# Pool's per-expert copies of weight pieces from staging into the ring: the waits and semaphore counts of the mixture-of-experts loop

A Trainium2 kernel in raw Bass, reviewed for correctness before it was run.

## The reference

~~~python
import math
import jax
import jax.numpy as jnp
from jax import lax
import numpy as np
D_MODEL = 1024
BATCH = 1
SEQ = 256
DEPTH = 1
CTX_LEN = 256
GRID_W = 64
GDN_HEADS = 8
GDN_DK = 64
GDN_DV = 64
SSD_HEADS = 8
SSD_HEADDIM = 64
SSD_GROUPS = 2
SSD_STATE = 128
CONV_W = 5
CHUNK = 64
N_EXPERTS = 32
TOP_K = 4
D_EXPERT = 1024
SWIGLU_LIMIT = 7.0
SWIGLU_ALPHA = 1.702
MOE_BLOCK = 256
EPS = 1e-6
GDN_QK = GDN_HEADS * GDN_DK
GDN_V = GDN_HEADS * GDN_DV
GDN_CONV_CH = 2 * GDN_QK + GDN_V
GDN_COLS = GDN_CONV_CH + GDN_V + 4 * GDN_HEADS
SSD_INNER = SSD_HEADS * SSD_HEADDIM
SSD_BC = SSD_GROUPS * SSD_STATE
SSD_CONV_CH = SSD_INNER + 2 * SSD_BC
SSD_COLS = SSD_CONV_CH + SSD_INNER + 2 * SSD_HEADS
IN_COLS = GDN_COLS + SSD_COLS
D_MIX = GDN_V + SSD_INNER
kernel_name = "hybrid_gdn_ssd_moe_diffusion_layer"
def rms_norm(x, w):
    xf = x.astype(jnp.float32)
    y = xf * lax.rsqrt(jnp.mean(xf * xf, axis=-1, keepdims=True) + EPS)
    return (y * w.astype(jnp.float32)).astype(x.dtype)
def l2norm(t):
    return t * lax.rsqrt(jnp.sum(t * t, axis=-1, keepdims=True) + EPS)
def modulate(x, w, shift, scale):
    return rms_norm(x, w) * (1 + scale) + shift
def dwconv(x, w):
    ch = x.shape[-1]
    return lax.conv_general_dilated(
        x, w[:, None, :].astype(x.dtype), window_strides=(1,),
        padding=[(CONV_W // 2, CONV_W // 2)],
        dimension_numbers=('NWC', 'WIO', 'NWC'), feature_group_count=ch)
def gdn_scan(k, v, beta, g, s0, q):
    Bn, H, T, dk = k.shape
    dv = v.shape[-1]
    nc = T // CHUNK
    ck = lambda t: t.reshape(t.shape[:2] + (nc, CHUNK) + t.shape[3:])
    k, v, beta, g = ck(k), ck(v), ck(beta), ck(g)
    G = jnp.cumsum(g, axis=-1)
    idx = jnp.arange(CHUNK)
    rel = G[..., :, None] - G[..., None, :]
    kb = k * beta[..., None]
    strict = idx[:, None] > idx[None, :]
    lmat = jnp.einsum('bhncd,bhnsd->bhncs', kb, k) * jnp.exp(jnp.where(strict, rel, -jnp.inf))
    mmat = lmat + jnp.eye(CHUNK, dtype=lmat.dtype)
    rhs = jnp.concatenate([v * beta[..., None], kb * jnp.exp(G)[..., None]], axis=-1)
    sol = lax.linalg.triangular_solve(mmat, rhs, left_side=True, lower=True, unit_diagonal=True)
    U, W = sol[..., :dv], sol[..., dv:]
    g_last = G[..., -1]
    k_dec = k * jnp.exp(g_last[..., None] - G)[..., None]
    if s0 is None:
        s0 = jnp.zeros((Bn, H, dk, dv), jnp.float32)
    collect = q is not None
    def step(S, inp):
        w_c, u_c, kd_c, gl_c = inp
        v_new = u_c - jnp.einsum('bhcd,bhde->bhce', w_c, S)
        s_next = S * jnp.exp(gl_c)[..., None, None] + jnp.einsum('bhcd,bhce->bhde', kd_c, v_new)
        return s_next, ((S, v_new) if collect else None)
    mv = lambda t: jnp.moveaxis(t, 2, 0)
    s_fin, ys = lax.scan(step, s0, (mv(W), mv(U), mv(k_dec), mv(g_last)))
    if not collect:
        return None, s_fin
    s_starts = jnp.moveaxis(ys[0], 0, 2)
    v_new = jnp.moveaxis(ys[1], 0, 2)
    q = ck(q)
    incl = idx[:, None] >= idx[None, :]
    attn = jnp.einsum('bhncd,bhnsd->bhncs', q, k) * jnp.exp(jnp.where(incl, rel, -jnp.inf))
    o = (jnp.einsum('bhncd,bhnde->bhnce', q * jnp.exp(G)[..., None], s_starts)
         + jnp.einsum('bhncs,bhnse->bhnce', attn, v_new))
    return o.reshape(Bn, H, T, dv), s_fin
def gdn_group(u, conv_w, A_log, dt_bias, norm_w, init, with_out):
    Bn, T, _ = u.shape
    H = GDN_HEADS
    qkv = jax.nn.silu(dwconv(u[..., :GDN_CONV_CH], conv_w)).astype(jnp.float32)
    heads = lambda t, d: t.reshape(Bn, T, H, d).transpose(0, 2, 1, 3)
    k = l2norm(heads(qkv[..., GDN_QK:2 * GDN_QK], GDN_DK))
    v = heads(qkv[..., 2 * GDN_QK:], GDN_DV)
    q = (l2norm(heads(qkv[..., :GDN_QK], GDN_DK)) * GDN_DK ** -0.5) if with_out else None
    ba = u[..., GDN_CONV_CH + GDN_V:].astype(jnp.float32).reshape(Bn, T, 4, H).transpose(2, 0, 3, 1)
    beta = jax.nn.sigmoid(ba[:2])
    g = -jnp.exp(A_log)[:, None, :, None] * jax.nn.softplus(ba[2:] + dt_bias[:, None, :, None])
    s0f, s0b = (None, None) if init is None else init
    flip = lambda t: None if t is None else jnp.flip(t, axis=2)
    o_f, s_f = gdn_scan(k, v, beta[0], g[0], s0f, q)
    o_b, s_b = gdn_scan(flip(k), flip(v), flip(beta[1]), flip(g[1]), s0b, flip(q))
    if not with_out:
        return None, (s_f, s_b)
    z = heads(u[..., GDN_CONV_CH:GDN_CONV_CH + GDN_V].astype(jnp.float32), GDN_DV)
    o = rms_norm(o_f + flip(o_b), norm_w) * jax.nn.silu(z)
    return o.transpose(0, 2, 1, 3).reshape(Bn, T, GDN_V).astype(u.dtype), (s_f, s_b)
def ssd_scan(x, bm, dt, A, s0, cm):
    Bn, G, Hg, T, P = x.shape
    N = bm.shape[-1]
    nc = T // CHUNK
    x = x.reshape(Bn, G, Hg, nc, CHUNK, P)
    bm = bm.reshape(Bn, G, nc, CHUNK, N)
    dt = dt.reshape(Bn, G, Hg, nc, CHUNK)
    acum = jnp.cumsum(dt * A[:, :, None, None], axis=-1)
    a_last = acum[..., -1]
    s_chunk = jnp.einsum('bgnsk,bghns,bghnsp->bghnkp', bm, jnp.exp(a_last[..., None] - acum) * dt, x)
    if s0 is None:
        s0 = jnp.zeros((Bn, G, Hg, N, P), jnp.float32)
    collect = cm is not None
    def step(s, inp):
        sc, al = inp
        return s * jnp.exp(al)[..., None, None] + sc, (s if collect else None)
    s_fin, s_starts = lax.scan(step, s0, (jnp.moveaxis(s_chunk, 3, 0), jnp.moveaxis(a_last, 3, 0)))
    if not collect:
        return None, s_fin
    s_starts = jnp.moveaxis(s_starts, 0, 3)
    cm = cm.reshape(Bn, G, nc, CHUNK, N)
    idx = jnp.arange(CHUNK)
    incl = idx[:, None] >= idx[None, :]
    seg = jnp.exp(jnp.where(incl, acum[..., :, None] - acum[..., None, :], -jnp.inf)) * dt[..., None, :]
    cb = jnp.einsum('bgnck,bgnsk->bgncs', cm, bm)
    y = (jnp.einsum('bgncs,bghncs,bghnsp->bghncp', cb, seg, x)
         + jnp.einsum('bgnck,bghnkp->bghncp', cm, s_starts) * jnp.exp(acum)[..., None])
    return y.reshape(Bn, G, Hg, T, P), s_fin
def ssd_group(u, conv_w, conv_b, A_log, dt_bias, D_skip, norm_w, init, with_out):
    Bn, T, _ = u.shape
    G, Hg, P, N = SSD_GROUPS, SSD_HEADS // SSD_GROUPS, SSD_HEADDIM, SSD_STATE
    xbc = jax.nn.silu(dwconv(u[..., :SSD_CONV_CH], conv_w) + conv_b).astype(jnp.float32)
    xh = xbc[..., :SSD_INNER].reshape(Bn, T, G, Hg, P).transpose(0, 2, 3, 1, 4)
    bm = xbc[..., SSD_INNER:SSD_INNER + SSD_BC].reshape(Bn, T, G, N).transpose(0, 2, 1, 3)
    cm = xbc[..., SSD_INNER + SSD_BC:].reshape(Bn, T, G, N).transpose(0, 2, 1, 3) if with_out else None
    dt_raw = u[..., SSD_CONV_CH + SSD_INNER:].astype(jnp.float32).reshape(Bn, T, 2, G, Hg).transpose(2, 0, 3, 4, 1)
    dt = jax.nn.softplus(dt_raw + dt_bias.reshape(2, 1, G, Hg, 1))
    A = -jnp.exp(A_log).reshape(2, G, Hg)
    s0f, s0b = (None, None) if init is None else init
    fx = lambda t: jnp.flip(t, axis=3)
    fb = lambda t: None if t is None else jnp.flip(t, axis=2)
    y_f, s_f = ssd_scan(xh, bm, dt[0], A[0], s0f, cm)
    y_b, s_b = ssd_scan(fx(xh), fb(bm), fx(dt[1]), A[1], s0b, fb(cm))
    if not with_out:
        return None, (s_f, s_b)
    y = y_f + fx(y_b) + D_skip.reshape(G, Hg, 1, 1) * xh
    y = y.transpose(0, 3, 1, 2, 4).reshape(Bn, T, G, Hg * P)
    z = jax.nn.silu(u[..., SSD_CONV_CH:SSD_CONV_CH + SSD_INNER].astype(jnp.float32)).reshape(Bn, T, G, Hg * P)
    y = rms_norm(y * z, norm_w.reshape(G, Hg * P))
    return y.reshape(Bn, T, SSD_INNER).astype(u.dtype), (s_f, s_b)
def moe(h, w_router, b_router, w_gate, b_gate, w_up, b_up, w_down, b_down):
    lead = h.shape[:-1]
    t = h.reshape(-1, D_MODEL)
    n_tok = t.shape[0]
    logits = t.astype(jnp.float32) @ w_router.astype(jnp.float32) + b_router.astype(jnp.float32)
    top_v, top_e = lax.top_k(logits, TOP_K)
    gates = jax.nn.softmax(top_v, axis=-1)
    n_assign = n_tok * TOP_K
    e_flat = top_e.reshape(-1)
    tok_flat = jnp.arange(n_assign, dtype=jnp.int32) // TOP_K
    order = jnp.argsort(e_flat)
    e_sorted = e_flat[order]
    counts = jnp.bincount(e_flat, length=N_EXPERTS)
    padded = (counts + MOE_BLOCK - 1) // MOE_BLOCK * MOE_BLOCK
    pad_end = jnp.cumsum(padded)
    pad_start = pad_end - padded
    grp_start = jnp.cumsum(counts) - counts
    dest = pad_start[e_sorted] + jnp.arange(n_assign) - grp_start[e_sorted]
    n_blocks = -(-n_assign // MOE_BLOCK) + N_EXPERTS
    cap = n_blocks * MOE_BLOCK
    row_tok = jnp.zeros((cap,), jnp.int32).at[dest].set(tok_flat[order])
    row_gate = jnp.zeros((cap,), jnp.float32).at[dest].set(gates.reshape(-1)[order])
    block_e = jnp.minimum(jnp.searchsorted(pad_end, jnp.arange(n_blocks) * MOE_BLOCK, side='right'), N_EXPERTS - 1)
    def block_step(out, inp):
        toks, gw, e = inp
        xb = t[toks]
        a = jnp.minimum(xb @ w_gate[e] + b_gate[e], SWIGLU_LIMIT)
        b = jnp.clip(xb @ w_up[e] + b_up[e], -SWIGLU_LIMIT, SWIGLU_LIMIT)
        hid = a * jax.nn.sigmoid(SWIGLU_ALPHA * a) * (b + 1)
        y = hid @ w_down[e] + b_down[e]
        return out.at[toks].add((y * gw[:, None]).astype(out.dtype)), None
    out, _ = lax.scan(block_step, jnp.zeros_like(t),
                      (row_tok.reshape(n_blocks, MOE_BLOCK), row_gate.reshape(n_blocks, MOE_BLOCK), block_e))
    return out.reshape(lead + (D_MODEL,))
def setup_inputs(seed: int = 0) -> dict:
    key = jax.random.key(seed)
    ks = jax.random.split(key, 32)
    f32 = jnp.float32
    L, D, H = DEPTH, D_MODEL, GDN_HEADS
    nrm = lambda k, shape, s: jax.random.normal(k, shape, f32) * s
    gain = lambda k, shape: 1.0 + 0.05 * jax.random.normal(k, shape, f32)
    def dt_bias(k, shape):
        dt = jnp.exp(jax.random.uniform(k, shape, f32, math.log(1e-3), math.log(1e-1)))
        return dt + jnp.log(-jnp.expm1(-dt))
    return {
        "x": nrm(ks[0], (BATCH, SEQ, D), 1.0),
        "c": nrm(ks[1], (BATCH, D), 1.0),
        "ctx": nrm(ks[2], (BATCH, CTX_LEN, D), 1.0),
        "c_ctx": nrm(ks[3], (D,), 1.0),
        "w_ada": nrm(ks[4], (L, D, 6 * D), 0.5 * D ** -0.5),
        "b_ada": nrm(ks[5], (L, 6 * D), 0.02),
        "norm_pre_mix": gain(ks[6], (L, D)),
        "norm_post_mix": gain(ks[7], (L, D)),
        "norm_pre_ffn": gain(ks[8], (L, D)),
        "norm_post_ffn": gain(ks[9], (L, D)),
        "w_in": nrm(ks[10], (L, D, IN_COLS), D ** -0.5),
        "gdn_conv_w": nrm(ks[11], (L, CONV_W, GDN_CONV_CH), CONV_W ** -0.5),
        "gdn_A_log": jnp.log(jax.random.uniform(ks[12], (L, 2, H), f32, 1.0, 16.0)),
        "gdn_dt_bias": dt_bias(ks[13], (L, 2, H)),
        "gdn_norm_w": gain(ks[14], (L, GDN_DV)),
        "ssd_conv_w": nrm(ks[15], (L, CONV_W, SSD_CONV_CH), CONV_W ** -0.5),
        "ssd_conv_b": nrm(ks[16], (L, SSD_CONV_CH), 0.02),
        "ssd_A_log": jnp.log(jax.random.uniform(ks[17], (L, 2, SSD_HEADS), f32, 1.0, 16.0)),
        "ssd_dt_bias": dt_bias(ks[18], (L, 2, SSD_HEADS)),
        "ssd_D": gain(ks[19], (L, SSD_HEADS)),
        "ssd_norm_w": gain(ks[20], (L, SSD_INNER)),
        "w_out": nrm(ks[21], (L, D_MIX, D), D_MIX ** -0.5),
        "w_router": nrm(ks[22], (L, D, N_EXPERTS), D ** -0.5),
        "b_router": nrm(ks[23], (L, N_EXPERTS), 0.01),
        "w_gate": nrm(ks[24], (L, N_EXPERTS, D, D_EXPERT), D ** -0.5),
        "b_gate": nrm(ks[25], (L, N_EXPERTS, D_EXPERT), 0.02),
        "w_up": nrm(ks[26], (L, N_EXPERTS, D, D_EXPERT), D ** -0.5),
        "b_up": nrm(ks[27], (L, N_EXPERTS, D_EXPERT), 0.02),
        "w_down": nrm(ks[28], (L, N_EXPERTS, D_EXPERT, D), D_EXPERT ** -0.5),
        "b_down": nrm(ks[29], (L, N_EXPERTS, D), 0.02),
    }
def reference(x, c, ctx, c_ctx, w_ada, b_ada, norm_pre_mix, norm_post_mix, norm_pre_ffn, norm_post_ffn,
              w_in, gdn_conv_w, gdn_A_log, gdn_dt_bias, gdn_norm_w, ssd_conv_w, ssd_conv_b, ssd_A_log,
              ssd_dt_bias, ssd_D, ssd_norm_w, w_out, w_router, b_router, w_gate, b_gate, w_up, b_up,
              w_down, b_down):
    Bn, n_lat, _ = x.shape
    rows = n_lat // GRID_W
    to_col = lambda t: t.reshape(Bn, rows, GRID_W, -1).transpose(0, 2, 1, 3).reshape(Bn, n_lat, -1)
    from_col = lambda t: t.reshape(Bn, GRID_W, rows, -1).transpose(0, 2, 1, 3).reshape(Bn, n_lat, -1)
    xc = ctx
    for l in range(DEPTH):
        last = l == DEPTH - 1
        mod = (jax.nn.silu(c) @ w_ada[l] + b_ada[l])[:, None, :]
        mod_c = jax.nn.silu(c_ctx) @ w_ada[l] + b_ada[l]
        sh1, sc1, g1, sh2, sc2, g2 = jnp.split(mod, 6, axis=-1)
        csh1, csc1, cg1, csh2, csc2, cg2 = jnp.split(mod_c, 6, axis=-1)
        gdn_p = (gdn_conv_w[l], gdn_A_log[l], gdn_dt_bias[l], gdn_norm_w[l])
        ssd_p = (ssd_conv_w[l], ssd_conv_b[l], ssd_A_log[l], ssd_dt_bias[l], ssd_D[l], ssd_norm_w[l])
        uc = modulate(xc, norm_pre_mix[l], csh1, csc1) @ w_in[l]
        gdn_c, gdn_state = gdn_group(uc[..., :GDN_COLS], *gdn_p, None, not last)
        ssd_c, ssd_state = ssd_group(uc[..., GDN_COLS:], *ssd_p, None, not last)
        u = modulate(x, norm_pre_mix[l], sh1, sc1) @ w_in[l]
        gdn_o, _ = gdn_group(u[..., :GDN_COLS], *gdn_p, gdn_state, True)
        ssd_o, _ = ssd_group(to_col(u[..., GDN_COLS:]), *ssd_p, ssd_state, True)
        m = jnp.concatenate([gdn_o, from_col(ssd_o)], axis=-1) @ w_out[l]
        x = x + g1 * rms_norm(m, norm_post_mix[l])
        f = moe(modulate(x, norm_pre_ffn[l], sh2, sc2), w_router[l], b_router[l], w_gate[l], b_gate[l],
                w_up[l], b_up[l], w_down[l], b_down[l])
        x = x + g2 * rms_norm(f, norm_post_ffn[l])
        if not last:
            mc = jnp.concatenate([gdn_c, ssd_c], axis=-1) @ w_out[l]
            xc = xc + cg1 * rms_norm(mc, norm_post_mix[l])
            fc = moe(modulate(xc, norm_pre_ffn[l], csh2, csc2), w_router[l], b_router[l], w_gate[l], b_gate[l],
                     w_up[l], b_up[l], w_down[l], b_down[l])
            xc = xc + cg2 * rms_norm(fc, norm_post_ffn[l])
    return x
_drawn_inputs = setup_inputs
def setup_inputs(seed=0):
    import zlib
    import numpy as np
    out = dict(_drawn_inputs(seed))
    spreads = {}
    factors = {'norm_post_ffn': 3.794,
     'gdn_norm_w': 4.224,
     'ssd_conv_b': 4.276,
     'ssd_D': 5.197,
     'ssd_norm_w': 3.864,
     'b_router': 4.253,
     'b_gate': 8.0,
     'b_up': 8.0,
     'b_down': 8.0}
    for name, (base, spread) in spreads.items():
        noise = np.random.default_rng([zlib.crc32(name.encode()), seed]).standard_normal(out[name].shape)
        drawn = base * np.exp(spread * noise) if base else spread * noise
        out[name] = jnp.asarray(drawn.astype(out[name].dtype))
    for name, factor in factors.items():
        out[name] = (out[name] * factor).astype(out[name].dtype)
    return out
~~~

## The kernel before

This version passed the check below.

Parts that the change does not touch are left out, as marked.

~~~python
from contextlib import ExitStack
import concourse.bass as bass
from concourse import mybir
F32 = mybir.dt.float32
BF16 = mybir.dt.bfloat16
I32 = mybir.dt.int32
ALU = mybir.AluOpType
ACT = mybir.ActivationFunctionType
AX = mybir.AxisListType
P = 128
D = 1024
KT = D // P
CTX = SEQ = 256
ROWS, GRID_W = 4, 64
H = 8
C = 64
NT = 4
EPS = 1e-6
E_N, TOP_K = 32, 4
SLOT = 64
MAX_MORE = SEQ * TOP_K // SLOT - 1
BLOCKS = 48
HALF_E = E_N // 2
LIMIT, ALPHA = 7.0, 1.702
BIG = 1e30
ARENA = 53093
LEVELS = (2, 4, 8, 16, 32)
PIECES = 6
AHEAD = 3
CHUNK_W = 1024
FM = ([("k", i, True) for i in range(4)] + [("q", i, False) for i in range(4)]
      + [("v", i, True) for i in range(4)] + [("xs", i, True) for i in range(4)]
      + [("b", i, True) for i in range(2)] + [("c", i, False) for i in range(2)])
NFM = len(FM)
NKQ = 8
TURNED = []
# ... lines 37 to 41 left out
ADA_AT = 1
SOLVE_AT = 11
CONSTS = {}
# ... lines 45 to 54 left out
NCONST = _const_layout()
NFIRST = CONSTS["tri"][0]
# ... lines 57 to 140 left out
AT = lay_out_sbuf()
def layer_program(nc, book, x, ctx, consts, cc, b_ada, w_ada, wfm, wz, wsm, cols, small, wrow, w_out, w_router,
                  w_gate, w_up, w_down, b_gate, b_up, b_down, out):
    stack = ExitStack()
    with stack:
        arena = stack.enter_context(nc.sbuf_tensor("arena", [P, ARENA], F32))
        intab = stack.enter_context(nc.sbuf_tensor("intab", [1, 96], I32))
        ps = [stack.enter_context(nc.psum_tensor(f"bank{i}", [P, 512], F32))[:, :] for i in range(8)]
        known = {}
        def sems(name):
            if name not in known:
                known[name] = stack.enter_context(nc.semaphore(name))
# ... lines 153 to 234 left out
        DT = view(area("DT"), 4, H, C)
        MT = view(area("MT"), 2, 32, C)
# ... lines 237 to 240 left out
        WT = [view(area("WT", 1024 * t, 1024) if t < 2 else area("kT", 1024 * (t - 2), 1024), 4, 2, 128) for t in range(NT)]
# ... lines 242 to 257 left out
        SS = [view(area(n, lo, 1024), 2, 512) for n, lo in (("XTf", 0), ("XTf", 1024), ("k_tm", 0), ("k_tm", 1024))]
# ... lines 259 to 277 left out
        GT = view(area("GT"), 2, 128)
# ... lines 279 to 310 left out
        block_b = route(BLOCKS)
        table = route(96)
        prel = route(2, 1)
        gsel = route(2, 1)
# ... lines 315 to 330 left out
        def _(sp):
            L = lane("sp")
# ... lines 333 to 451 left out
        def _(pe):
            L = lane("pe")
# ... lines 454 to 941 left out
            L.stage("moe")
            pe.sem_inc(*L.open_loop())
            L.stage("route")
            pe.wait_ge(*L.at("in", "wr", 1))
# ... lines 946 to 1035 left out
            L.turn = None
            pe.wait_ge(*L.at("dve", "table"))
            with pe.Fori(2, HALF_E + 1) as i:
                block_of_rows(i, expert_of(i))
# ... lines 1040 to 1052 left out
        def _(act):
            L = lane("act")
# ... lines 1055 to 1314 left out
            L.stage("moe")
            act.sem_inc(*L.open_loop())
            def block_of_rows(turn):
                L.begin_turn(turn)
# ... lines 1319 to 1332 left out
            L.turn = None
            act.wait_ge(*L.at("dve", "table"))
            n_more = act.value_load(intab[0:1, 80:81], min_val=0, max_val=MAX_MORE)
            with act.Fori(0, MAX_MORE) as k:
# ... lines 1337 to 1350 left out
        def _(dve):
            L = lane("dve")
# ... lines 1353 to 1728 left out
            O = view(area("O"), 2, 512)
# ... lines 1730 to 1895 left out
            L.stage("moe")
            dve.sem_inc(*L.open_loop())
            L.stage("table")
            v.tensor_scalar(extra, cnt, float(SLOT), 1.0, ALU.is_gt, ALU.add).then_inc(*L.mark())
            v.memset(onesr, 1.0).then_inc(*L.mark())
# ... lines 1901 to 1910 left out
            dve.wait_ge(*L.own())
            v.tensor_scalar(table[:, 0:BLOCKS], block_e, float(E_N - 1), None, ALU.min).then_inc(*L.mark())
            v.tensor_copy(table[:, BLOCKS:BLOCKS + 32], cum).then_inc(*L.mark())
            v.tensor_scalar(table[:, 80:81], cum[:, 31:32], float(-E_N), None, ALU.add).then_inc(*L.mark())
            dve.wait_ge(*L.own())
            v.tensor_copy(intab[0:1, 0:81], table[0:1, 0:81]).then_inc(*L.mark("table"))
            v.tensor_tensor(passed, passed, extra.unsqueeze(1).broadcast_to([P, BLOCKS, 32]), ALU.mult).then_inc(*L.mark())
            dve.wait_ge(*L.own())
# ... lines 1919 to 1974 left out
                v.reciprocal(newt[:, t, 10:11], newt[:, t, 9:10]).then_inc(*L.mark())
                refine_from(8, slice(t, t + 1))
                for c_ in range(2):
                    s_ = slice(512 * c_, 512 * c_ + 512)
                    v.scalar_tensor_tensor(out=acc[:, t, s_], in0=ps[3 + 2 * t + c_][:, :], scalar=newt[:, t, 12:13], in1=rows[2][:, s_],
                                           op0=ALU.mult, op1=ALU.mult).then_inc(*L.mark())
                dve.wait_ge(*L.own())
                v.tensor_tensor(final[:, t], acc[:, t], xin[:, t], ALU.add).then_inc(*L.mark("out", t))
        @block.gpsimd
        def _(pool):
            L = lane("pool")
            g_ = nc.gpsimd
            L.stage("proj")
            for half, step in enumerate(("xmTA", "xmT")):
                pool.wait_ge(*L.at("act", step, 2))
                pool.wait_ge(*L.at("dve", step, 3))
                for r in range(ROWS):
                    four = slice(4 * half, 4 * half + 4)
                    dst = xmT[:, four, 512:768].rearrange("p k (w r) -> p k w r", r=ROWS)[:, :, :, r]
                    pool.wait_ge(*L.own())
                    g_.tensor_copy(dst, xmT[:, four, 256 + 64 * r:320 + 64 * r]).then_inc(*L.mark("perm", half))
            pool.wait_ge(*L.at("in", "const", 2))
            for half in range(2):
                r = slice(64 * half, 64 * half + 64)
                pool.wait_ge(*L.own())
                g_.tensor_copy(negc[r], neg[r, :, 64 * half:64 * half + 64]).then_inc(*L.mark())
                pool.wait_ge(*L.own())
                g_.tensor_copy(eye64[r], ident[r, 64 * half:64 * half + 64]).then_inc(*L.mark("eye64"))
                pool.wait_ge(*L.own())
                g_.tensor_copy(tric[r], tri[r, :, 64 * half:64 * half + 64]).then_inc(*L.mark())
            pool.wait_ge(*L.own())
            g_.tensor_tensor(eye32, eye64[:, 0:32], eye64[:, 32:64], ALU.add).then_inc(*L.mark("eye32"))
            pool.wait_ge(*L.own())
            g_.tensor_scalar(negs, eye64.unsqueeze(1).broadcast_to([P, 2, C]), -BIG, None, ALU.mult).then_inc(*L.mark())
            pool.wait_ge(*L.own())
            g_.tensor_tensor(negs, negs, negc, ALU.add).then_inc(*L.mark())
            own = view(area("own"), 3, 32)
            for i in range(4):
                r = slice(32 * i, 32 * i + 32)
                pool.wait_ge(*L.own())
                g_.tensor_copy(own[r, 0:2], tri[r, :, 32 * i:32 * i + 32]).then_inc(*L.mark())
                pool.wait_ge(*L.own())
                g_.tensor_copy(own[r, 2], ident[r, 32 * i:32 * i + 32]).then_inc(*L.mark())
                pool.wait_ge(*L.own())
                g_.tensor_copy(mQ[r], qmask[r, LEVELS.index(16), :, 32 * i:32 * i + 32]).then_inc(*L.mark())
            pool.wait_ge(*L.own())
            g_.tensor_scalar(own[:, 2], own[:, 2], 1.5, None, ALU.mult).then_inc(*L.mark())
            for d in range(2):
                pool.wait_ge(*L.own())
                g_.tensor_tensor(mX[:, d], own[:, 1 - d], mQ[:, d], ALU.add).then_inc(*L.mark())
                pool.wait_ge(*L.own())
                g_.tensor_tensor(mX[:, d], mX[:, d], own[:, 2], ALU.subtract).then_inc(*L.mark("masks"))
            for i in range(NKQ):
                kind, j, both = FM[i]
                src = {"k": kT, "q": qT}[kind][:, j]
                pool.wait_ge(*L.at("act", "silu", i))
                pool.wait_ge(*L.own())
                g_.tensor_tensor(norm_of(i), src, src, ALU.mult).then_inc(*L.mark("sq", i))
            def start_decay(G):
                t, d = divmod(G, 2)
                reach = negc if t >= 2 else negs
                pool.wait_ge(*L.own())
                g_.tensor_tensor(DTs[G], reach[:, d].unsqueeze(1).broadcast_to([P, H, C]),
                                 Gs[:, t, 8 * d:8 * d + 8].unsqueeze(2).broadcast_to([P, H, C]), ALU.subtract).then_inc(*L.mark("NG", G))
            def steps_of(G):
                t, d = divmod(G, 2)
                pool.wait_ge(*L.own())
                g_.tensor_tensor(steps[G], tric[:, d].unsqueeze(1).broadcast_to([P, H, C]),
                                 gA[:, t, 8 * d:8 * d + 8].unsqueeze(2).broadcast_to([P, H, C]), ALU.mult).then_inc(*L.mark("steps", G))
            pool.wait_ge(*L.at("dve", "Gs"))
            pool.wait_ge(*L.at("pe", "ada", 11))
            for G in range(4):
                steps_of(G)
                start_decay(G)
            for i in range(NKQ):
                kind, j, both = FM[i]
                dst = {"k": kT, "q": qT}[kind][:, j]
                pool.wait_ge(*L.at("act", "rn", i))
                pool.wait_ge(*L.own())
                g_.tensor_tensor(dst, dst, norm_of(i), ALU.mult).then_inc(*L.mark("kT", i))
            pool.wait_ge(*L.at("dve", "row", 11))
            pool.wait_ge(*L.own())
            g_.memset(area("Y8"), 0.0).then_inc(*L.mark())
            pool.wait_ge(*L.own())
            g_.memset(view(area("Y8"), 4, 64)[:, :, 0:64:9], 1.0).then_inc(*L.mark("Y8"))
            pool.wait_ge(*L.at("act", "ekd"))
            pool.wait_ge(*L.own())
            g_.tensor_tensor(ekdb, ekd[:, :, 0:16], beta, ALU.mult).then_inc(*L.mark())
            pool.wait_ge(*L.at("dve", "eglb"))
            for par in range(2):
                r = slice(64 * par, 64 * par + 64)
                for c_ in range(8):
                    for d in range(2):
                        pool.wait_ge(*L.own())
                        g_.tensor_copy(eglS[r, step_of(c_, d), d], eglb[r, c_ % 2, c_ // 2, 8 * d + par:8 * d + 8:2]).then_inc(*L.mark("eglS"))
            pool.wait_ge(*L.at("pe", "row", 11))
            for G in range(4, 8):
                steps_of(G)
                start_decay(G)
            pool.wait_ge(*L.own())
            pool.nop().then_inc(*L.mark("end", "proj"))
            barrier(pool, L, "proj")
            L.stage("delta")
            def keg(G):
                t, d = divmod(G, 2)
                if G >= 4:
                    pool.wait_ge(*L.at("pe", "W", G // 2 - 2))
                pool.wait_ge(*L.own())
                g_.tensor_tensor(keG[:, G % 4], view(k_tm[:, t], H, C),
                                 eG[:, t, 8 * d:8 * d + 8].unsqueeze(2).broadcast_to([P, H, C]), ALU.mult).then_inc(*L.mark("keG", G))
            def unit_diagonal(G):
                t, d = divmod(G, 2)
                u = MT[:, t // 2, 16 * d + 8 * (t % 2):16 * d + 8 * (t % 2) + 8]
                pool.wait_ge(*L.at("dve", "packed", G // 4))
                for half in range(2):
                    pool.wait_ge(*L.own())
                    g_.affine_select(out=u, in_=u, compare_op=ALU.not_equal, fill=1.0, base=-64 * half,
                                     pattern=[[0, H], [-1, C]], channel_multiplier=1).then_inc(*L.mark("unit", G))
            def last_decays(t):
                for d in range(2):
                    pool.wait_ge(*L.own())
                    g_.tensor_tensor(view(kdS[:, 2 * t + d], H, C), view(k_tm[:, t], H, C),
                                     ekdb[:, t, 8 * d:8 * d + 8].unsqueeze(2).broadcast_to([P, H, C]), ALU.mult).then_inc(*L.mark("kdS", t))
            for G in range(4):
                keg(G)
            pool.wait_ge(*L.at("dve", "MT", 7))
            pool.wait_ge(*L.own())
            g_.memset(area("XTf"), 0.0).then_inc(*L.mark("XTf"))
            pool.wait_ge(*L.at("dve", "XT0", 1))
            for G in range(4, 8):
                unit_diagonal(G)
            for t in range(NT):
                last_decays(t)
            for G in range(4):
                t, d = divmod(G, 2)
                pool.wait_ge(*L.at("dve", "MT", 4 + G))
                pool.wait_ge(*L.own())
                g_.tensor_tensor(sM[:, G], negc[:, d].unsqueeze(1).broadcast_to([P, H, C]),
                                 Gc[:, 2 + t, 16 + 8 * d:24 + 8 * d].unsqueeze(2).broadcast_to([P, H, C]), ALU.subtract).then_inc(*L.mark("sNG", G))
            pool.wait_ge(*L.own())
            g_.tensor_tensor(wss, ekd[:, :, 16:32], sp_[:, :, 16:32], ALU.mult).then_inc(*L.mark("wss"))
            for t in range(2):
                g_.tensor_tensor(view(zs[:, t], H, C), view(zs[:, t], H, C), gnw.unsqueeze(1).broadcast_to([P, H, C]), ALU.mult).then_inc(*L.mark("zg", t))
            for G in range(4, 8):
                keg(G)
            pool.wait_ge(*L.at("pe", "T", 1))
            for t, d in ((0, 0), (1, 1), (1, 0), (0, 1)):
                pool.wait_ge(*L.own())
                g_.tensor_tensor(xw[0][:, t, d], view(xs_tm[:, t], H, C),
                                 wss[:, t, 8 * d:8 * d + 8].unsqueeze(2).broadcast_to([P, H, C]), ALU.mult).then_inc(*L.mark("xw", t, d))
            for half in range(2):
                r = slice(64 * half, 64 * half + 64)
                pool.wait_ge(*L.own())
                g_.tensor_tensor(view(dskip_eye, H, C)[r], ident[r, 64 * half:64 * half + 64].unsqueeze(1).broadcast_to([64, H, C]),
                                 dskip[r].unsqueeze(2).broadcast_to([64, H, C]), ALU.mult).then_inc(*L.mark())
            def skip(t):
                pool.wait_ge(*L.at("act", "sM", 2 * t))
                pool.wait_ge(*L.own())
                s_ = sM[:, 2 * t].rearrange("p h c -> p (h c)")
                g_.tensor_tensor(s_, s_, dskip_eye, ALU.add).then_inc(*L.mark("skip", t))
            def ssd_fade(n, d):
                c_ = step_of(n, d)
                e_ = eglb[:, c_ % 2, c_ // 2, 16 + 8 * d:24 + 8 * d].unsqueeze(2).broadcast_to([P, H, C])
                pool.wait_ge(*L.at("act" if n == 1 else "dve", "SS", n, d))
                pool.wait_ge(*L.own())
                g_.tensor_tensor(view(state_of(n + 1)[:, d], H, C), view(state_of(n)[:, d], H, C), e_, ALU.mult).then_inc(*L.mark("SSe", n, d))
            fades = {1: ((1, 0), (1, 1)), 2: ((2, 0),), 3: ((2, 1),), 4: ((3, 0),), 5: ((3, 1), (4, 0)),
                     6: ((4, 1), (5, 0), (5, 1), (6, 0), (6, 1))}
            for n in range(1, 7):
                cur = S[:, n - 4] if n >= 4 else Sx
                pool.wait_ge(*L.at("dve", "S", n))
                e_ = eglS[:, n].rearrange("p a b -> p (a b)").unsqueeze(2).broadcast_to([P, 8, C])
                pool.wait_ge(*L.own())
                g_.tensor_tensor(view(Se[:, n % 2], 8, C), view(cur, 8, C), e_, ALU.mult).then_inc(*L.mark("Se", n))
                for m, d in fades[n]:
                    ssd_fade(m, d)
                if n == 4:
                    skip(0)
            skip(1)
            pool.wait_ge(*L.own())
            L.stage("route")
            pool.wait_ge(*L.at("in", "wr", 1))
            pool.wait_ge(*L.at("act", "rcols"))
            g_.tensor_tensor(wrs, wr, rcols[:, 0].unsqueeze(2).broadcast_to([P, KT, 32]), ALU.mult).then_inc(*L.mark("wrs"))
            pool.wait_ge(*L.at("in", "b_part", 9))
            pool.wait_ge(*L.at("act", "b_all"))
            pool.wait_ge(*L.own())
            g_.tensor_tensor(b_all, b_all, b_rt, ALU.add).then_inc(*L.mark("b_all"))
            pool.wait_ge(*L.at("act", "hparts", 0, 1))
            pool.wait_ge(*L.own())
            g_.tensor_tensor(x1[:, 1], hm[:, 1], hparts[:, 0, 1], ALU.subtract).then_inc(*L.mark("rest", 1))
            pool.wait_ge(*L.at("pe", "logit", 1))
            g_.memset(GT.rearrange("p a b -> p (a b)"), 0.0).then_inc(*L.mark())
            g_.memset(ysb, 0.0).then_inc(*L.mark("zeros"))
            L.stage("moe")
            pool.sem_inc(*L.open_loop())
            def move_up(blocks, expert):
                for n in range(PIECES):
                    pool.wait_ge(sems(f"in_ring{n}"), expert * 16 + 16)
                    pool.wait_ge(*L.at("pe", "piece", n, turn=blocks))
                    pool.wait_ge(*L.at("dve", "table"))
                    for lo in range(0, 4096, CHUNK_W):
                        g_.tensor_copy(area("ring", 4096 * n + lo, CHUNK_W), places[n % AHEAD][:, lo:lo + CHUNK_W]).then_inc(*L.mark("copy", n))
            pool.wait_ge(*L.at("dve", "table"))
            with pool.Fori(1, E_N) as i:
                L.begin_turn(i)
                move_up(pool.value_load(intab[0:1, bass.ds(i + (BLOCKS - 1), 1)], min_val=1, max_val=BLOCKS - 1), i)
                L.end_turn()
def kernel(**inputs):
    import numpy as np
    import concourse.bacc as bacc
    from concourse.bass_utils import run_bass_kernel_spmd
    a = {k: np.asarray(v) for k, v in inputs.items()}
    def all_rows(v):
        return np.broadcast_to(v.reshape(1, -1), (P, v.size))
    def channels(v, n):
        return v.reshape(n, P).T if v.ndim == 1 else v.T.reshape(n, P, -1).transpose(1, 0, 2)
    w_in = a["w_in"][0]
    fm_at = {"q": 0, "k": 512, "v": 1024, "xs": 2080, "b": 2592, "c": 2848}
    def k_tiles(w):
        return w.reshape(KT, P, -1).transpose(1, 0, 2).reshape(P, -1)
    wfm = np.stack([k_tiles(w_in[:, fm_at[k] + 128 * j:fm_at[k] + 128 * j + 128]) for k, j, _ in FM])
    wz = np.stack([k_tiles(w_in[:, c0:c0 + 512]).reshape(P, KT, 512) for c0 in (1536, 2080 + 1024)])
    wsm = k_tiles(np.concatenate([w_in[:, 2048:2080], w_in[:, 2080 + 1536:2080 + 1552]], axis=1))
    cols = np.concatenate([channels(a["norm_pre_mix"][0], 8),
                           channels(np.concatenate([a["gdn_conv_w"][0], a["ssd_conv_w"][0]], axis=1), 20).reshape(P, 100),
                           channels(a["ssd_conv_b"][0], 8)], axis=1)
    small = np.concatenate([all_rows(a[n][0]) for n in ("gdn_A_log", "ssd_A_log", "gdn_dt_bias", "ssd_dt_bias",
                                                        "ssd_D", "gdn_norm_w", "ssd_norm_w", "b_router")]
                           + [np.zeros((P, 40), np.float32)], axis=1)
    wrow = np.concatenate([all_rows(a[n][0]) for n in ("norm_post_mix", "norm_pre_ffn", "norm_post_ffn")], axis=1)
    cc = np.stack([a["c"][0].reshape(KT, P), a["c_ctx"].reshape(KT, P)]).transpose(2, 1, 0).reshape(P, 2 * KT)
    arrays = {
        "x": a["x"][0], "ctx": a["ctx"][0], "consts": constants(np), "cc": cc, "b_ada": a["b_ada"],
        "w_ada": a["w_ada"][0], "wfm": wfm, "wz": wz, "wsm": wsm, "cols": cols, "small": small, "wrow": wrow,
        "w_out": a["w_out"][0], "w_router": k_tiles(a["w_router"][0]), "w_gate": a["w_gate"][0], "w_up": a["w_up"][0],
        "w_down": a["w_down"][0], "b_gate": a["b_gate"][0], "b_up": a["b_up"][0], "b_down": a["b_down"][0],
    }
    arrays = {k: np.ascontiguousarray(v) for k, v in arrays.items()}
    book = None
    for _ in range(2):
        nc = bacc.Bacc("TRN2", target_bir_lowering=False, num_devices=1)
        aps = {k: nc.dram_tensor(f"in_{k}", v.shape, F32, kind="ExternalInput").ap() for k, v in arrays.items()}
        out = nc.dram_tensor("out_0", (SEQ, D), F32, kind="ExternalOutput").ap()
        book = Book(book)
        layer_program(nc, book, out=out, **aps)
    result = run_bass_kernel_spmd(nc, [{f"in_{k}": v for k, v in arrays.items()}], core_ids=[0])
    return result.results[0]["out_0"].reshape(1, SEQ, D)
def constants(np):
    p, q = np.arange(P)[:, None], np.arange(P)[None, :]
    same = (p // C == q // C)
    z = {}
    z["ident"] = (p == q)
    z["tri"] = np.concatenate([same & (p <= q), same & (p >= q)], axis=1)
    reach = [same & (p <= q), same & (p >= q)]
    z["neg"] = np.concatenate([np.where(r, 0.0, -BIG) for r in reach], axis=1)
    z["same"] = same
    z["row"] = np.concatenate([(p == C * half) & (q >= 0) for half in range(2)], axis=1)
    def level(n, d, c, s):
        if d:
            c, s = s, c
        block = (c // (2 * n) == s // (2 * n)) & (c % (2 * n) >= n) & (s % (2 * n) < n)
        return (c == s) * 1.0 - block
    z["qmask"] = np.concatenate([level(n, d, p, q) for n in LEVELS for d in range(2)], axis=1)
    z["m1t"] = np.concatenate([level(1, d, q, p) for d in range(2)], axis=1)
    z["pick"] = (p % 32 == np.arange(2)[None, :])
    z["first"] = (np.arange(32)[None, :] < 2) & (p == 0)
    z["rowb"] = (p % 32 == 0) & (q >= 0)
    z["before"] = (p < q)
    z["ones"] = np.ones((P, P))
    z["slots"] = (q % SLOT) + 0 * p
    z["iota32"] = np.arange(32)[None, :] + 0 * p
    z["eps"] = np.full((P, 1), EPS)
    z["lnq"] = np.full((P, 1), np.log(C ** -0.5))
    z["zero"] = np.zeros((P, 1))
    z["eye96"] = (p % 32 == np.arange(32)[None, :]) & (p < 96)
    z["k16"] = np.arange(16)[None, :] + 0 * p
    return np.concatenate([np.asarray(z[n], np.float32) for n in CONSTS], axis=1)
~~~

## The change

For each expert, `move_up` copies six weight pieces from three staging places into the ring. A piece is copied once its load has landed and the tensor engine has finished with the old contents. The wait on the expert table is already made before the loop, so the copy of it inside each piece is dropped. In its place Pool's own lane gets one more counted step at the start of each piece, which the two-pass `Book` folds into every target.

~~~diff
--- before.py
+++ after.py
@@ -2171,9 +2171,9 @@
             def move_up(blocks, expert):
                 for n in range(PIECES):
                     pool.wait_ge(sems(f"in_ring{n}"), expert * 16 + 16)
                     pool.wait_ge(*L.at("pe", "piece", n, turn=blocks))
-                    pool.wait_ge(*L.at("dve", "table"))
+                    pool.sem_inc(*L.mark())
                     for lo in range(0, 4096, CHUNK_W):
                         g_.tensor_copy(area("ring", 4096 * n + lo, CHUNK_W), places[n % AHEAD][:, lo:lo + CHUNK_W]).then_inc(*L.mark("copy", n))
             pool.wait_ge(*L.at("dve", "table"))
             with pool.Fori(1, E_N) as i:
~~~

## The check

The check is the build for the chip, then a run in the instruction-level simulator with its race detector on. The run must end, and the outputs must be finite and agree with the reference within bounds. The ways it can end:

A. it passes
B. a data race: two accesses to the same memory (SBUF, PSUM or DRAM) that nothing orders, a PSUM bank conflict among them
C. a semaphore race: a wait that different increments can meet, or an increment or clear that is not ordered with a wait and can change what the wait sees
D. deadlock or hang: instructions wait on each other for ever, whether the build finds the cycle, the simulator stops, or the run times out
E. NaN or inf turns up in an output or on the way
F. wrong values: finite, but they differ from the reference by more than the check allows
G. a read of memory that was never written or still holds another tile's data, or an access out of bounds
H. the build refuses the kernel: no space, an operand or instruction that the hardware rules do not allow, or a check of the builder such as low-precision accumulation
I. the chip stops the program with an error

## The review, before the run

**What the removed wait ordered.** `pool.wait_ge(*L.at("dve", "table"))` still stands directly before `with pool.Fori(1, E_N) as i:`. Pool's sequencer keeps program order, so everything in the loop still follows the table. The `value_load` of `intab` is covered. Dropping the inner wait loses nothing.

**Counts.** Before the change a turn made 6 × 4 = 24 marks; now it makes 6 × 5 = 30. The program is built twice with `Book(book)`, so the per-turn stride and offsets should be learnt anew. Targets stay reachable, and no wait should starve for lack of increments. `sem_inc` with a lane's pair is already used as `pool.sem_inc(*L.open_loop())`, so the form is accepted.

**Who relies on Pool's lane.** The code that waits on `("copy", n)` lies in left-out parts. The dataflow requires two waiters. The loader must not refill `places[n % AHEAD]` before piece n is copied out, with three places for six pieces. The tensor engine must not read the ring piece before the copy has landed. Both need the last of the four `tensor_copy` instructions to be complete.

**What the new increment means.** The copies use `.then_inc(*L.mark("copy", n))`, an increment on the completion of an engine instruction. `pool.sem_inc(*L.mark())` is executed by the sequencer. The Trainium skill's PSUM page says that the sequencer waits only for earlier instructions to be dispatched, so such an increment is no sign of completion. Both kinds now land on one semaphore.

With base b at the start of a turn:
- piece 0: `sem_inc` makes b+1, and the copies make b+2 to b+5. The target of `("copy", 0)` is b+5.
- piece 1: the sequencer passes `in_ring1` and `("pe", "piece", 1)`, then increments at once. Neither wait says anything about piece 0's copies.

So b+5 can be reached by the first `sem_inc`, three copies and piece 1's `sem_inc`, with the fourth copy still writing. A wait for b+5 can therefore be met by different sets of increments. The released waiter could read or overwrite the last `CHUNK_W` = 1024 columns too early.

**Does anything close the gap?** For piece 3, `in_ring3` follows a load that should wait for copy 0, which shares its place. That says nothing about copy 2, the one just before. The same holds at the turn's edge: piece 0 of the next turn waits on a place last used by piece 3, not on copy 5. `move_up` has no `L.own()` before the increment.

Elsewhere the kernel is careful here. `pool.nop().then_inc(*L.mark("end", "proj"))` comes directly after `pool.wait_ge(*L.own())`. The `open_loop` increment comes just after a switch of stage, apparently on a semaphore with nothing yet in flight.

**Checked and found safe.**
- The four copies of a piece increment in the order of one engine, so the old scheme was sound.
- Shapes, slices, dtypes and `area("ring", 4096 * n + lo, CHUNK_W)` are unchanged.
- No memory becomes unwritten, and no numerics change.
- No PSUM bank is touched by Pool.

**Least trust:** `pool.sem_inc(*L.mark())` sharing the lane semaphore with copies still in flight. The race detector should object to the semaphore itself. It could instead name the ring or staging bytes. A pass needs a simulator that orders `sem_inc` behind the engine's completions.

Chances: A 0.12, B 0.12, C 0.68, D 0.04, E 0.005, F 0.015, G 0.005, H 0.01, I 0.005.

Forecast: C

## The result

The version failed with a semaphore race.

~~~text
SemaphoreRace: SP (I-181) waits for semaphore $149 pool_moe >= 35, which can be met by Pool (I-6089) (incremented it to 30), Pool (I-6121) (incremented it to 31), Pool (I-6122) (incremented it to 32), Pool (I-6123) (incremented it to 33), Pool (I-6124) (incremented it to 34), Pool (I-6125) (incremented it to 35) and also by Pool (I-6089) (incremented it to 30), Pool (I-6121) (incremented it to 31), Pool (I-6122) (incremented it to 32), Pool (I-6123) (incremented it to 33), Pool (I-6124) (incremented it to 34), Pool (I-6130) (incremented it to 36): on hardware the wait may pass after either.
~~~

## The repair

A later version passed the same check. Against the failing version:

~~~diff
--- before.py
+++ after.py
@@ -2166,19 +2166,19 @@
             pool.wait_ge(*L.at("pe", "logit", 1))
             g_.memset(GT.rearrange("p a b -> p (a b)"), 0.0).then_inc(*L.mark())
             g_.memset(ysb, 0.0).then_inc(*L.mark("zeros"))
             L.stage("moe")
             pool.sem_inc(*L.open_loop())
             def move_up(blocks, expert):
                 for n in range(PIECES):
                     pool.wait_ge(sems(f"in_ring{n}"), expert * 16 + 16)
                     pool.wait_ge(*L.at("pe", "piece", n, turn=blocks))
-                    pool.sem_inc(*L.mark())
+                    pool.sem_inc(sems("pool_go"), 1)
                     for lo in range(0, 4096, CHUNK_W):
                         g_.tensor_copy(area("ring", 4096 * n + lo, CHUNK_W), places[n % AHEAD][:, lo:lo + CHUNK_W]).then_inc(*L.mark("copy", n))
             pool.wait_ge(*L.at("dve", "table"))
             with pool.Fori(1, E_N) as i:
                 L.begin_turn(i)
                 move_up(pool.value_load(intab[0:1, bass.ds(i + (BLOCKS - 1), 1)], min_val=1, max_val=BLOCKS - 1), i)
                 L.end_turn()
 def kernel(**inputs):
     import numpy as np
~~~

## Why

**The fault.** The changed line is `pool.sem_inc(*L.mark())`, placed in `move_up` after the piece's two remaining waits and before its four copies. The copies carry `.then_inc(*L.mark("copy", n))`. Both take their semaphore from the same lane, so on `pool_moe` two kinds of increment mix. One is made by the sequencer when it reaches the instruction. The other comes when a copy has finished.

**The arithmetic of the message.** A piece now makes five marks, one `sem_inc` and four copies, and a turn of six pieces makes 30. The wait is for 35, which is 30 + 5, the end of a turn's first piece counted from 30.

- I-6121 (to 31) fits the piece's `sem_inc`.
- I-6122 to I-6125 (to 32, 33, 34, 35) fit its four copies.
- I-6130 (to 36) fits the next piece's `sem_inc`.

The second set in the message leaves out I-6125, the fourth copy, and puts I-6130 in its place. That is 30 and five single steps, again 35.

Nothing between I-6125 and I-6130 makes the later one wait for the earlier. The next piece waits on `in_ring{n}` and on `("pe", "piece", n)` with its own `n`. In the code shown, neither is tied to the previous piece's copies, and the tool found no ordering either. There is no `L.own()` there. So the sequencer may raise the count while the fourth copy still runs, and SP's wait can then pass one copy early.

Two pieces of the design are sound. The targets are consistent, since the failing wait is already the rebuilt number. The old scheme also held: four copies per piece on one engine, and no increment that could overtake them.

**The repair.** One line changes: `pool.sem_inc(sems("pool_go"), 1)`. The step goes to a semaphore of its own and no longer calls `L.mark()`, so a piece counts four again. Only completed copies now raise `pool_moe` inside `move_up`, and the target for a piece cannot be reached without its fourth copy. This cures the race, because the early increment can no longer stand in for a copy. No wait on `pool_go` appears in the code shown, and with none the step orders nothing; it could as well be left out (not run).

The wait `pool.wait_ge(*L.at("dve", "table"))` that the change took from the loop has nothing to do with the fault. The repair does not bring it back, and that version passed. The same wait before `pool.Fori(1, E_N)` covers the loop.

A `pool.wait_ge(*L.own())` before the lane increment should also order the two, at the cost of a stall at each piece (not run).

**Not settled.** The code of `open_loop` and of SP's block is left out. I-6089, which brings the count to 30, is probably the opening increment by one turn's stride: it is listed alone for the whole 30, and its number is below that of the first piece's step. What SP does after the wait is not visible. A refill of the staging place that the first piece used is the likely reading, since `places[n % AHEAD]` gives pieces 0 and 3 the same place.

## On a chip

Yes, it could do harm: the Trainium skill's PSUM page says that the sequencer waits only for earlier instructions to be dispatched, so a bare increment can land while a copy is in flight and free SP early. If SP then refills that staging place, as the buffer rotation suggests, the last 1024 columns of a piece could be overwritten while they are being copied. The early release rests on that page and the code; the damaged weights were not run on a chip.

## The review in hindsight

The review was right, in both letter and mechanism. The deciding step was to ask what kind of increment the new mark was, rather than only whether the counts still balanced: "Both kinds now land on one semaphore." It then worked the first piece through from a base b, with a target of b+5 that the first `sem_inc`, three copies and the next piece's `sem_inc` can also meet. The tool's two sets are exactly these, with b = 30.

It also closed the obvious suspect first, by finding the table wait still in front of the loop, and the repaired version passed without the inner wait. It looked for anything that would hold the next piece's increment back, and found none in the waits on `in_ring{n}` and `("pe", "piece", n)`. The waiter was in left-out code, and its guess that the loader was one of two waiters agrees with SP in the message. No real flaw shows.

## What to carry to other kernels

When a counted semaphore gains an increment, check who performs it: one attached to an engine instruction marks completion, while a bare `sem_inc` marks only that the sequencer got there. Balanced totals are not enough if the two kinds share a semaphore, because a later bare increment that nothing holds back can stand in for an unfinished earlier instruction. For every target, ask whether it can be reached with one of the intended increments missing. Give the bare step its own semaphore, as the version that passed does.
